# A change to a kernel

A Trainium2 kernel in Tile. Each change is traced through the code before it is run; then its result is given, and at the end why.

## The inputs

From the reference program:

~~~python
D_MODEL = 1024
BATCH = 1
SEQ = 256
DEPTH = 2
MEM_LEN = 256
EPS = 1e-6
D_FF = 2816
CONV_WIDTH = 3
CONV_CH = D_MODEL // 2
SWA_HEADS = 8
SWA_KV_HEADS = 2
SWA_HEAD_DIM = 64
WINDOW = 128
MOBA_HEADS = 8
MOBA_KV_HEADS = 4
MOBA_HEAD_DIM = D_MODEL // MOBA_HEADS
MOBA_BLOCK = 256
MOBA_TOPK = 3
MOBA_Q_CHUNK = 16
REL_BUCKETS = 32
REL_MAX_DIST = 128
REL_HEADS = SWA_HEADS
XA_HEADS = 4
XA_HEAD_DIM = 128
XA_W = XA_HEADS * XA_HEAD_DIM
N_EVEN = (DEPTH + 1) // 2
N_ODD = DEPTH // 2
SWA_Q_W = SWA_HEADS * SWA_HEAD_DIM
SWA_KV_W = SWA_KV_HEADS * SWA_HEAD_DIM
EVEN_IN = 3 * CONV_CH + SWA_Q_W + 2 * SWA_KV_W
EVEN_MIX = CONV_CH + SWA_Q_W
MOBA_Q_W = MOBA_HEADS * MOBA_HEAD_DIM
MOBA_KV_W = MOBA_KV_HEADS * MOBA_HEAD_DIM
ODD_IN = MOBA_Q_W + 2 * MOBA_KV_W
kernel_name = 'hybrid_shortconv_swa_moba_macaron'
_drawn_inputs = setup_inputs
def setup_inputs(seed: int = 0) -> dict:
    key = jax.random.key(seed)
    ks = jax.random.split(key, 32)
    f32 = jnp.float32
    def w(k, shape, fan_in):
        return jax.random.normal(k, shape, f32) * fan_in ** -0.5
    def gain(k, shape):
        return 1.0 + 0.02 * jax.random.normal(k, shape, f32)
    return {
        'x': jax.random.normal(ks[0], (BATCH, SEQ, D_MODEL), f32),
        'mem': jax.random.normal(ks[1], (BATCH, MEM_LEN, D_MODEL), f32),
        'ffn1_norm': gain(ks[2], (DEPTH, D_MODEL)),
        'ffn1_w_gate': w(ks[3], (DEPTH, D_MODEL, D_FF), D_MODEL),
        'ffn1_w_up': w(ks[4], (DEPTH, D_MODEL, D_FF), D_MODEL),
        'ffn1_w_down': w(ks[5], (DEPTH, D_FF, D_MODEL), D_FF),
        'mix_norm': gain(ks[6], (DEPTH, D_MODEL)),
        'ev_w_in': w(ks[7], (N_EVEN, D_MODEL, EVEN_IN), D_MODEL),
        'ev_conv_w': w(ks[8], (N_EVEN, CONV_WIDTH, CONV_CH), CONV_WIDTH),
        'ev_sinks': 0.5 * jax.random.normal(ks[9], (N_EVEN, SWA_HEADS), f32),
        'ev_w_out': w(ks[10], (N_EVEN, EVEN_MIX, D_MODEL), EVEN_MIX),
        'od_w_in': w(ks[11], (N_ODD, D_MODEL, ODD_IN), D_MODEL),
        'od_w_out': w(ks[12], (N_ODD, MOBA_Q_W, D_MODEL), MOBA_Q_W),
        'rel_bias': 0.2 * jax.random.normal(ks[13], (REL_BUCKETS, REL_HEADS), f32),
        'xa_norm': gain(ks[14], (DEPTH, D_MODEL)),
        'xa_w_q': w(ks[15], (DEPTH, D_MODEL, XA_W), D_MODEL),
        'xa_w_kv': w(ks[16], (DEPTH, D_MODEL, 2 * XA_W), D_MODEL),
        'xa_w_o': w(ks[17], (DEPTH, XA_W, D_MODEL), XA_W),
        'mem_norm': gain(ks[18], (D_MODEL,)),
        'ffn2_norm': gain(ks[19], (DEPTH, D_MODEL)),
        'ffn2_w_gate': w(ks[20], (DEPTH, D_MODEL, D_FF), D_MODEL),
        'ffn2_w_up': w(ks[21], (DEPTH, D_MODEL, D_FF), D_MODEL),
        'ffn2_w_down': w(ks[22], (DEPTH, D_FF, D_MODEL), D_FF),
        'final_norm': gain(ks[23], (D_MODEL,)),
    }
def setup_inputs(seed=0):
    import zlib
    import numpy as np
    out = dict(_drawn_inputs(seed))
    spreads = {}
    factors = {'ffn1_norm': 4.157,
     'ev_sinks': 5.402,
     'xa_norm': 8.0,
     'mem_norm': 8.0,
     'ffn2_norm': 6.158,
     'final_norm': 2.901}
    for name, (base, spread) in spreads.items():
        noise = np.random.default_rng([zlib.crc32(name.encode()), seed]).standard_normal(out[name].shape)
        drawn = base * np.exp(spread * noise) if base else spread * noise
        out[name] = __import__('jax').numpy.asarray(drawn.astype(out[name].dtype))
    for name, factor in factors.items():
        out[name] = (out[name] * factor).astype(out[name].dtype)
    return out
~~~

## The kernel

This version passes the check below. Parts that the changes do not touch are left out, as marked.

~~~python
import heapq
import math
from collections import deque
from contextlib import ExitStack
from itertools import chain
import numpy as np
import concourse.bacc as bacc
import concourse.bass as bass
import concourse.tile as tile
from concourse import mybir
from concourse.bass_utils import run_bass_kernel_spmd
from concourse.masks import make_identity
# ... lines 13 to 18 left out
DRAM = bass.MemoryType.DRAM
P = 128
D = 1024
KT = D // P
S = 256
FF = 2816
FT = FF // P
# ... lines 26 to 32 left out
BLK = 8
CHUNK = 16
SIDE = 4
FIRST = KT * SIDE
STEP = S + KT + SIDE * P
NTILES = 4 * (2 * KT * FT + FT * KT) + KT * 18 + KT * KT + KT * 16 + KT * KT + 2 * (KT * 12 + 4 * KT)
CHUNKS = (NTILES - FIRST) // CHUNK
SEVEN = 12
# ... lines 41 to 50 left out
class Stream:
    AHEAD_BLOCKS = 4
    AHEAD_CHUNKS = 3
    BUFS = 5
    def __init__(self, nc, pool, first, src):
        self.nc, self.pool, self.first, self.src = nc, pool, first, src
        self.taken = 0
        self.order, self.place = [], []
        self.sums = {}
        self.raw, self.split = {}, {}
# ... lines 61 to 65 left out
        self.part = None
        self.pin = None
    def _raw(self):
        return self.pool.tile([P, CHUNK * P], F32, name="raw", bufs=4)
    def load_first(self):
        rows = []
        for k in range(KT):
# ... lines 73 to 75 left out
            cuts = (0, S + KT + P, STEP) if k == 0 else (0, STEP)
# ... lines 77 to 97 left out
    def begin(self):
# ... lines 99 to 101 left out
        hi = self.pool.tile([P, BLK * P], F32R, name="whi", bufs=self.BUFS)
        lo = self.pool.tile([P, BLK * P], F32R, name="wlo", bufs=self.BUFS)
# ... lines 104 to 107 left out
        return hi, lo, self.sums[v]() if v in ADDED else self.raw[c], left, right
    def piece(self, block, i, j):
        hi, lo, raw, left, right = block
        o = left + i * P if i < BLK // 2 else right + (i - BLK // 2) * P
        src, at = raw[:, o:o + (j - i) * P], slice(i * P, j * P)
# ... lines 113 to 123 left out
    def fill(self):
# ... lines 125 to 129 left out
        cuts = (0, BLK // 2, BLK) if self.fine else (0, BLK)
# ... lines 131 to 135 left out
    def take(self, name, layer, row, col, n=1, rows=1, other=None):
        i = self.taken
        self.taken += n
        for k in range(n if name else 0):
            at = k % 2 * P
            tile = ((name, layer, row, col + k * P, 1) if n == 1 else
                    ((name, other)[k // 2], layer, row, col + at, 1) if other else
                    (name, layer, row, col + 2 * at + k // 2, 2) if rows == 1 else
                    (name, layer, row + at, col + k // 2, 2))
            if i + k < FIRST:
                self.order.append(tile)
            else:
                v, o = divmod(i + k - FIRST, CHUNK)
                self.place.append((self.ring(v), o, tile))
        b, o = divmod(i, BLK)
        assert o + n <= BLK and n in (1, 4)
        self._load_to(self.chunk_of(b)[0] + 1 + self.AHEAD_CHUNKS)
        self._due_to(b + 1 + self.AHEAD_BLOCKS)
        while self.n_split <= b:
            self.fill()
        if self.part and self.n_split == b + 1 and o + n > BLK // 2:
            self.step()
        hi, lo = self.split[b]
        return hi[:, o * P:(o + n) * P], lo[:, o * P:(o + n) * P]
class Order:
# ... lines 161 to 164 left out
    def after(self, delay, fn, cost):
        heapq.heappush(self.tasks, (self.t + delay, self.n, fn, cost))
        self.n += 1
    def run(self, fillers):
        fillers = deque(fillers)
        while self.tasks or fillers:
            if self.tasks and self.tasks[0][0] <= self.t:
                self._task()
                continue
            ready = fillers[0][0]() if fillers else math.inf
            if ready <= self.t or (fillers and not self.tasks):
                _, fn, cost = fillers.popleft()
                self.t = max(self.t, ready if ready < math.inf else self.t)
                self.t += cost
                fn()
            elif self.tasks and self.tasks[0][0] <= ready:
                self.t = self.tasks[0][0]
                self._task()
            else:
                self.t = ready
    def _task(self):
        _, _, fn, cost = heapq.heappop(self.tasks)
# ... lines 187 to 190 left out
def paired(t):
    return t.rearrange("p (b a) -> p a b", b=2)
# ... lines 193 to 196 left out
class Split:
    def __init__(self, t):
        v = t.rearrange("p (b m a) -> p b m a", b=2, m=2)
        self.v, self.hi, self.lo = v, v[:, :, 0], v[:, :, 1]
        self.both = paired(t)
        self.high, self.low = self.both[:, :P], self.both[:, P:]
def build(nc, tc, ctx, a):
    consts = ctx.enter_context(tc.tile_pool(name="consts", bufs=1))
    wpool = ctx.enter_context(tc.tile_pool(name="wpool", bufs=1))
    act = ctx.enter_context(tc.tile_pool(name="act", bufs=1))
    psum = ctx.enter_context(tc.tile_pool(name="psum", bufs=1, space=PSUM))
    dram = ctx.enter_context(tc.tile_pool(name="dram", bufs=1, space=DRAM))
    def acc_tile():
        return psum.tile([P, 512], F32, name="acc", bufs=4)
    def sc_tile():
        return psum.tile([P, 512], F32, name="sc", bufs=2)
    def tr_tile():
        return psum.tile([P, 512], F32, name="tr", bufs=2)
# ... lines 215 to 218 left out
    def p2():
        return act.tile([P, 512], F32R, name="p2", bufs=4)
# ... lines 221 to 224 left out
    ws = Stream(nc, wpool, a["w0"], a["w"])
# ... lines 226 to 237 left out
    for _ in range(WARM):
# ... lines 239 to 252 left out
        n.waiting = []
        n.keep = keep
        return n
    def normed_tile(n, k, src, stream=None, g=None, on_dve=False):
# ... lines 257 to 262 left out
        nc.vector.scalar_tensor_tensor(x2.lo, halves(src), g, x2.hi.bitcast(F32), op0=ALU.mult, op1=ALU.subtract)
# ... lines 264 to 282 left out
    def norm_scale(n, delay=2300, unpin=False, wide=True, turn=True):
        def sums():
            pt = tr_tile()
            ms = act.tile([P, 2], F32, name="ms", bufs=2)
            for t in range(2):
                part = n.acc[:, t * P:(t + 1) * P]
# ... lines 289 to 314 left out
    def when_scaled(n, fn):
        if n.ready:
            fn()
        else:
            n.waiting.append(fn)
    def mm(ps, w, x2, start, stop):
        nc.tensor.matmul(ps, w[0], x2.both, start=start, stop=False)
        nc.tensor.matmul(ps[:, :S], w[1], x2.high, start=False, stop=stop)
    def mm_narrow(ps, w, x2, start, stop):
        nc.tensor.matmul(ps[:, :S], w[0], x2.high, start=start, stop=False)
        nc.tensor.matmul(ps[:, :S], w[0], x2.low, start=False, stop=False)
        nc.tensor.matmul(ps[:, :S], w[1], x2.high, start=False, stop=stop)
    def join(out, ps):
        nc.scalar.activation(halves(out), unpaired(ps[:, S:]), AF.Copy)
        nc.vector.tensor_tensor(halves(out), unpaired(ps[:, :S]), halves(out), op=ALU.add)
        return out
    def copied(out, ps):
        nc.scalar.activation(halves(out), unpaired(ps[:, :S]), AF.Copy)
        return out
    def group(name, layer, c, n, evac, scaled=True):
        cell = []
        def part(ks):
            def go():
                if ks[0] == 0:
                    cell.append(acc_tile())
                ps = cell[0]
                for k in ks:
                    mm_narrow(ps, ws.take(name, layer, k * P, c), n.x[k], k == 0, k == KT - 1)
                if ks[-1] == KT - 1:
                    src = unpaired(ps[:, :S])
                    if not scaled:
                        evac(src)
                        return
                    if not n.ready:
                        src = halves(w1())
                        nc.scalar.activation(src, unpaired(ps[:, :S]), AF.Copy)
                    when_scaled(n, lambda: evac(src))
            return always, go, len(ks) * 327
        return [part(range(4)), part(range(4, 8))]
    def group_tok(name, layer, c, n, evac):
        ps = []
        def part(ks):
            def go():
                if ks[0] == 0:
                    ps.extend(acc_tile() for _ in range(2))
                for k in ks:
                    wh, wl = (paired(w) for w in ws.take(name, layer, k * P, c, 4))
# ... lines 362 to 369 left out
        return [part(range(k, k + 2)) for k in range(0, KT, 2)]
    def add_to_x(j, part, nxt):
        nc.vector.tensor_tensor(halves(x[:, j]), part, halves(x[:, j]), op=ALU.add)
        normed_tile(nxt, j, x[:, j], x)
    def split_into(x2, src):
        nc.scalar.activation(x2.hi, src, AF.Copy)
        nc.vector.tensor_tensor(x2.lo, src, x2.hi.bitcast(F32), op=ALU.subtract)
        return x2
    def h_tile():
        return Split(act.tile([P, 2 * S], F32R, name="h", bufs=FT))
    def split_tile(src):
        return split_into(h_tile(), src)
    def split_all(parts):
        for hi, _, src in parts:
            nc.scalar.activation(hi, src, AF.Copy)
        for hi, lo, src in parts:
            nc.vector.tensor_tensor(lo, src, hi.bitcast(F32), op=ALU.subtract)
    def to_tokens(tok, k):
        t = act.tile([P, 2 * S], F32, name="q2", bufs=2)
        tc.keep_in_program_order(nc.vector.transpose(t.rearrange("q (a g j) -> q g a j", a=4, g=4),
                                                     x[:, k:k + 2].rearrange("p k (u a i) -> p (k u) a i", u=2, a=4)))
        tc.keep_in_program_order(nc.sync.dma_start(tok[k // 2], t))
    def placed(at):
        return [at + o // 2 + i for i, o in enumerate(PLACES)]
    def quarters(which, layer):
        at, here = placed(AT[which, layer]), RING + 2 * list(AT).index((which, layer))
        return [a["w"][c] for c in (here, here + 1, ws.ring(at[2]), ws.ring(at[4]))]
    bases = {}
    def load_bases(which, layer, pin):
        w11, w12, w21, w22 = quarters(which, layer)
        bases[which, layer] = tiles = [act.tile([P, CHUNK * P], F32, name=name, bufs=1) for name in ("k2", "bias")]
        for t, w in zip(tiles, (w11, w12)):
            ins = nc.gpsimd.dma_start(t, w)
            if pin:
                tc.keep_in_program_order(ins)
        tc.keep_in_program_order(nc.gpsimd.dma_start(tiles[1], w22, accum_op=ALU.add))
    def ffn(which, layer, n, nxt, first=False, last=False):
# ... lines 407 to 409 left out
        def turned_back(f0, s, c):
            t = act.tile([P, 8 * c * 32], F32, name=(("v", "kT", "v", "k2", "kT", "v") if sevens else ("v", "k2") * 3)[f0 // 4], bufs=1)
            to = t.rearrange("p (b u c i) -> p u c b i", b=4, u=2, c=c)
            for u in range(2):
                nc.vector.transpose(to[:, u], s[u].rearrange("p (c b j) -> p c b j", c=c, b=4))
            d = dram.tile([P, 8 * c * 32], F32, name="turn", bufs=2)
# ... lines 416 to 419 left out
            back = t.rearrange("p (a u c i) -> p c u a i", a=4, u=2, c=c)
            def split():
                for i in range(c):
                    h[f0 + i] = x2 = h_tile()
                    hi, lo = (m.rearrange("p u (a i) -> p u a i", a=4) for m in (x2.hi, x2.lo))
                    tc.keep_in_program_order(nc.scalar.activation(hi, back[:, i], AF.Copy))
                    tc.keep_in_program_order(nc.vector.tensor_tensor(lo, back[:, i], hi.bitcast(F32), op=ALU.subtract))
            pe.after({0: 34000, 4: 34000, 8: 28000, SEVEN: 30000}.get(f0, 26000) if sevens else
                     28000 if f0 < FT // 4 * 4 - 4 else 22000, split, 0)
        def rows_of(name, c, bank, evac, other=None):
            ps = []
            def part(ks):
                def go():
                    if ks[0] == 0:
                        ps.extend(bank() for _ in range(2))
                    for k in ks:
                        wh, wl = (paired(w) for w in ws.take(name, layer, k * P, c, 4, other=other))
# ... lines 437 to 445 left out
            return [part(range(k, k + 2)) for k in range(0, KT, 2)]
        def hidden(f0):
            state = {}
            def r(u):
                return n.rcol[:, u:u + 1]
            def gated(ps):
                state["s"] = [w2() for _ in range(2)]
                for u in range(2):
                    nc.scalar.activation(state["s"][u], ps[u], AF.Silu, scale=r(u))
            def product(ps):
                for u, t in enumerate(state["s"]):
                    nc.vector.scalar_tensor_tensor(t, ps[u], r(u), t, op0=ALU.mult, op1=ALU.mult)
                turned_back(f0, state["s"], 4)
            def both(ps):
                ts = [w2()[:, :S] for _ in range(2)]
                for u, t in enumerate(ts):
# ... lines 462 to 469 left out
        def seven(f0, at):
            w11, w12, w21, w22 = quarters(which, layer)
            at = placed(at)
            for i, name in enumerate((gate, up)):
                for p in range(4):
                    for k in range(4):
                        ws.place.append((RING + 2 * list(AT).index((which, layer)) + i, 4 * p + k,
# ... lines 477 to 479 left out
            def add(t, w):
                tc.keep_in_program_order(nc.gpsimd.dma_start(t, w, accum_op=ALU.add))
                done.append(id(t))
# ... lines 483 to 490 left out
            def scaled(k):
                if k % 2 == 0:
                    sides["x", k // 2] = act.tile([P, 2, S], F32, name="p2", bufs=4)
                tc.keep_in_program_order(nc.scalar.activation(sides["x", k // 2][:, k % 2], x[:, k], AF.Copy,
                                                              scale=col(n.key, k)))
            def side(i):
                sides["t", i] = t = w2()
                for j in range(2):
                    at = slice(2 * j, 2 * j + 2)
                    k0, k1, q0, q1 = (sides["x", j + 2 * q][:, :, u * P:(u + 1) * P] for q in range(2) for u in range(2))
                    ahead = sides["t", 2 * (i - 2)].rearrange("p (k s) -> p k s", k=4)[:, at] if i > 1 else None
                    x0, x1, op = ((k0, k1, ALU.subtract), (q1, k1, ALU.subtract),
                                  (q1, ahead, ALU.add), (q0, ahead, ALU.subtract))[i]
                    out = t.rearrange("p (k s) -> p k s", k=4)[:, at]
                    tc.keep_in_program_order(nc.vector.tensor_tensor(out, x0, x1, op=op))
                hi, lo = (act.tile([P, 512], F32R, name="h", bufs=FT) for _ in range(2))
                nc.scalar.activation(hi, t, AF.Copy)
                nc.vector.tensor_tensor(lo, t, hi.bitcast(F32), op=ALU.subtract)
                for p in range(4):
                    sides[p, i] = [m[:, p * P:(p + 1) * P] for m in (hi, lo)]
            for k in range(KT):
                pe.after(4000+1000*k, lambda k=k: scaled(k), 0)
            for i, d in enumerate((13000,17500,22000,26500)):
                pe.after(d, lambda i=i: side(i), 0)
# ... lines 515 to 520 left out
            def product(left, evac, name=None, row=0):
                def go():
                    ps = tr_tile()
                    for p in range(4):
                        wh, wl = (paired(w) for w in ws.take(name, layer, row + p * P, f0 * P, 4))
# ... lines 526 to 532 left out
            def part(q, u):
# ... lines 534 to 537 left out
            def q1(ps):
                nc.scalar.activation(keep("q1"), ps, AF.Copy)
                add(one, w12)
            def q7(ps):
                nc.scalar.activation(keep("q7"), ps, AF.Copy)
                add(two, w11)
                pe.after(18000, lambda: add(two, w21), 0)
            def q5(ps):
                nc.scalar.activation(keep("q5"), ps, AF.Copy)
                add(one, w22)
            def q3(ps):
                nc.scalar.activation(keep("q3"), ps, AF.Copy)
# ... lines 550 to 553 left out
            def q6(ps):
                u2, u3, t = kept["q1"], kept["q7"], kept["q5"]
                tt(u2, u2, ps, op=ALU.subtract)
                tt(u3, u3, u2, op=ALU.add)
                tt(u2, u2, t, op=ALU.add)
                stt(t, t, -1.0, u3, op0=ALU.mult, op1=ALU.subtract)
                tt(u2, kept["q3"], u2, op=ALU.subtract)
# ... lines 561 to 567 left out
            return [product(part(0, 0), q1), product(mixed(0), q7), product(part(1, 0), q2, gate, 4 * P),
                    product(mixed(1), q5), product(mixed(3), q3, up, 4 * P), product(mixed(2), q6),
                    product(part(1, 1), q4)]
        def have(ks):
            return lambda: math.inf if any(h[k] is None for k in ks) else 0.0
        def down(j, ks, cell):
            def go():
                if ks[0] == 0:
                    cell.append((sc_tile if j in (4, 5) else acc_tile)())
                ps = cell[0]
                ws.fine = j == KT - 1
                for k in ks:
                    w = ws.take(f"{which}_w_down", layer, k * P, j * P)
                    (mm_narrow if ws.fine else mm)(ps, w, h[k], k == 0, k == FT - 1)
                if ks[-1] == FT - 1:
                    for part in (ps[:, :S],) if ws.fine else (ps[:, :S], ps[:, S:]):
                        nc.vector.scalar_tensor_tensor(halves(x[:, j]), unpaired(part), 0.5, halves(x[:, j]),
                                                       op0=ALU.mult, op1=ALU.add)
                    normed_tile(nxt, j, x[:, j], x)
                ws.flush()
            return have(ks), go, len(ks) * 327
        def downs():
            cells = [[] for _ in range(KT)]
            cuts = (0, SEVEN, FT // 4 * 4, FT) if sevens else (0, FT // 4 * 4 - 4, FT // 4 * 4, FT)
            return ([down(j, range(*cut), cells[j]) for cut in zip(cuts, cuts[1:]) for j in range(4)] +
                    [down(j, range(FT), cells[j]) for j in range(4, KT)])
        def down_tok():
            late = 2 * (ws.BUFS - 1)
            pss, got, mean = {}, {}, [EPS, EPS]
            def part(fs, *regions):
                c = regions[0][1] // 512
                def go():
                    for f in fs:
                        if (f, c) not in got:
                            got[f, c] = ws.take(f"{which}_w_down", layer, f * P, c * 512, 4)
                        for reg in regions:
# ... lines 604 to 607 left out
                            wh, wl = (paired(w)[:, (c0 - c * 512) // 2:(c1 - c * 512) // 2] for w in got[f, c])
# ... lines 609 to 612 left out
                    if fs[-1] == FT - 1:
                        for u, c0, c1 in regions:
                            pe.after(0 if c else 15000, lambda u=u, at=slice(c0, c1), ps=pss[u, c0, c1]: evac_tok(u, at, ps), 0)
                return have(fs), go, sum(len(fs) * (c1 - c0) * 654 // 512 for _, c0, c1 in regions)
            def evac_tok(u, at, ps):
                xtok = back["y"]
# ... lines 619 to 632 left out
                cuts = (0, 384, 704, D)
                nc.scalar.activation(xtok[:, u, :cuts[1]], xtok[:, u, :cuts[1]], AF.Copy, scale=r)
                nc.scalar.dma_start(out[:, :cuts[1]], xtok[:, u, :cuts[1]])
                for i, j in zip(cuts[1:], cuts[2:]):
                    nc.vector.tensor_scalar(xtok[:, u, i:j], xtok[:, u, i:j], r, None, op0=ALU.mult)
                    nc.sync.dma_start(out[:, i:j], xtok[:, u, i:j])
            end = range(FT - late, FT)
            right = ((0, 512, D), (1, 512, 768), (1, 768, D))
            return [part(range(i, i + 2), (0, 0, 512), (1, 0, 512)) for i in range(0, FT, 2)] + [
                part(range(FT - late), *right)] + [part(end, reg) for reg in right]
        if first:
            for k in range(KT):
                pe.after(12000 + 1800 * (k // 2), lambda k=k: squares(n, k, x), 0)
        norm_scale(n, 18900 if first else 7500 if sevens else 2300, unpin=True, turn=not first, wide=False)
        if last:
            gfin = []
            tok, back = dram.tile([KT // 2, P, 2 * S], F32, name="tok"), {}
            def from_tokens():
                t = act.tile([P, 2 * D], F32, name="bias", bufs=1)
                for b in range(4):
                    tc.keep_in_program_order(nc.gpsimd.dma_start(
# ... lines 654 to 656 left out
                def natural(k):
                    y = back["y"] = back.get("y") or act.tile([P, 2, D], F32, name="k2", bufs=1)
                    for u in range(2):
                        tc.keep_in_program_order(nc.scalar.activation(
                            y[:, u, k * P:(k + 1) * P].rearrange("q (p j) -> q p j", p=4), v[:, u, k // 2, k % 2], AF.Copy))
                for k in range(KT):
                    pe.after(28000+700*k, lambda k=k: natural(k), 0)
            def last_factors():
                gfin.extend(act.tile([P, 512], F32, name="p2", bufs=4) for _ in range(2))
                src = a["final_norm"]
                for i, g in enumerate(gfin):
                    tc.keep_in_program_order(nc.sync.dma_start(
                        g, bass.AP(tensor=src.tensor, offset=src.offset + i * 512, ap=[[0, P], [1, 512]])))
            pe.after(125000, last_factors, 0)
            for k in range(0, KT, 2):
                pe.after(16000 + 9000 * (k // 2), lambda k=k: to_tokens(tok, k), 0)
            pe.after(114500, from_tokens, 0)
        at = AT.get((which, layer))
        groups = [f0 for f0 in range(0, FT, 4) if at is None or f0 != SEVEN]
        ups = [f for f0 in groups for f in hidden(f0)]
        if at is not None:
            if which == "ffn2":
                load_bases(which, layer, False)
            if not layer:
                pe.after(118000, lambda: load_bases("ffn1", 1, True), 0)
            assert ws.taken == FIRST + at * CHUNK, (ws.taken, at)
            for i, f in enumerate(seven(SEVEN, at)):
                ups.insert(PLACES[i] + i, f)
        pe.run(ups + (down_tok() if last else downs()))
    def small(name):
        return act.tile([P, 2], F32, name=name, bufs=4)
    def normalize(pr, spans, den):
        inv = small("inv")
        nc.vector.reciprocal(inv, den)
        for t, (a0, a1) in enumerate(spans):
            nc.scalar.activation(pr[:, a0:a1], pr[:, a0:a1], AF.Copy, scale=inv[:, t:t + 1])
    CAUSAL = ((0, P), (P, 3 * P))
    FULL = ((0, S), (S, 2 * S))
    def softmax(pss, bias, sink):
        pr = w2()
        neg, den = small("neg"), small("den")
        for t, (a0, a1) in enumerate(CAUSAL):
            view = halves if len(pss[t].shape) == 3 else lambda v: v
            b = bias[:, :] if t else bias[:, P:]
            nc.vector.tensor_tensor_reduce(view(pr[:, a0:a1]), pss[t], view(b), -1.0,
                                           -NEG if sink is None else sink[1], ALU.add, ALU.min, neg[:, t:t + 1])
        for t, (a0, a1) in enumerate(CAUSAL):
            nc.scalar.activation(pr[:, a0:a1], pr[:, a0:a1], AF.Exp, bias=neg[:, t:t + 1], scale=-1.0,
# ... lines 705 to 712 left out
        normalize(pr, CAUSAL, den)
        return pr
    def q2_tile():
        return Split(act.tile([P, 2 * S], F32R, name="q2", bufs=2))
    def attend_all(n, q2, k2, v2, values, done):
        state = {}
        def go_scores():
            ps = state["ps"] = sc_tile()
            for t in range(2):
                out = ps[:, t * S:(t + 1) * S]
                qh, ql = (q2.v[:, t, m] for m in range(2))
                nc.tensor.matmul(out, qh, k2.high, start=True, stop=False)
                nc.tensor.matmul(out, qh, k2.low, start=False, stop=False)
                nc.tensor.matmul(out, ql, k2.high, start=False, stop=True)
            when_scaled(n, soft)
        def soft():
            ps, pr = state["ps"], w2()
# ... lines 730 to 732 left out
            for t, (a0, a1) in enumerate(FULL):
                nc.scalar.activation(halves(pr[:, a0:a1]), unpaired(ps[:, a0:a1]), AF.Exp, bias=neg[:, t:t + 1],
# ... lines 735 to 737 left out
            for t, (a0, a1) in enumerate(FULL):
                r = inv[:, t:t + 1]
                nc.vector.reciprocal(r, den[:, t:t + 1])
                if t == 0:
                    nc.vector.tensor_scalar(pr[:, a0:a1], pr[:, a0:a1], r, None, op0=ALU.mult)
                else:
                    nc.scalar.activation(pr[:, a0:a1], pr[:, a0:a1], AF.Copy, scale=r)
            ws.step()
            state["p"] = pr
            pe.after(4300, go_turn, 450)
        def go_turn():
            if len(turned) > 1:
                pe.after(500, go_turn, 0)
                return
            turned.append(True)
            pt, pr = tr_tile(), state["p"]
            for t in range(2):
                for u in range(2):
                    at = (2 * t + u) * P
                    nc.tensor.transpose(pt[:, at:at + P], pr[:, t * S + u * P:t * S + (u + 1) * P], ident)
            hi, lo = p2(), p2()
            nc.scalar.activation(hi, pt, AF.Copy)
            nc.vector.tensor_tensor(lo, pt, hi.bitcast(F32), op=ALU.subtract)
            ws.step()
            state["pT"] = [m.rearrange("p (b u a) -> p u a b", b=2, u=2) for m in (hi, lo)]
            pe.after(2200, go_weigh, 680)
        def go_weigh():
            if values() > pe.t:
                pe.after(min(values() - pe.t, 1300), go_weigh, 0)
                return
            turned.pop()
            out = tr_tile()[:, :S]
            hi, lo = state["pT"]
            for u in range(2):
                vh, vl = v2(u)
                nc.tensor.matmul(out, vh, hi[:, u], start=u == 0, stop=False)
                nc.tensor.matmul(out, vh, lo[:, u], start=False, stop=False)
                nc.tensor.matmul(out, vl, hi[:, u], start=False, stop=u == 1)
            done(split_tile(unpaired(out)))
# ... lines 777 to 783 stand in the diff
                pe.after(400, go_turn, 0)
                return
            turned.append(True)
            first, last = tr_tile(), tr_tile()
            for s, pr in enumerate(prs):
                for to, at in ((0, 0), (1, 1)):
                    nc.tensor.transpose(first[:, s * S + to * P:s * S + (to + 1) * P], pr[:, at * P:(at + 1) * P], ident)
            for s, pr in enumerate(prs):
                nc.tensor.transpose(last[:, s * P:(s + 1) * P], pr[:, 2 * P:3 * P], ident)
            hi, lo, end = p2(), p2(), p2()
            nc.scalar.activation(hi, first, AF.Copy)
            nc.vector.tensor_tensor(lo, first, hi.bitcast(F32), op=ALU.subtract)
            end = Split(end)
            nc.scalar.activation(end.hi, halves(last[:, :S]), AF.Copy)
            nc.vector.tensor_tensor(end.lo, halves(last[:, :S]), end.hi.bitcast(F32), op=ALU.subtract)
            state["pT"] = (paired(hi), paired(lo)), (end.high, end.low)
            pe.after(1600, go_weigh, 1000)
        def go_weigh():
            turned.clear()
            out = tr_tile()
            for t, (ph, pl) in enumerate(state["pT"]):
                ps = out if t == 0 else out[:, S:]
                vh, vl = v2(t)
                nc.tensor.matmul(ps, vh, ph, start=t == 0, stop=False)
                nc.tensor.matmul(ps, vh, pl, start=False, stop=False)
# ... lines 809 to 815 stand in the diff
            ps = sc_tile()
            for t, (out, kh, kl) in enumerate(((ps[:, :P], k2.hi[:, 0], k2.lo[:, 0]), (ps[:, P:3 * P], k2.high, k2.low))):
                qh, ql = (q2.v[:, t, m] for m in range(2))
                nc.tensor.matmul(out, qh, kh, start=True, stop=False)
                nc.tensor.matmul(out, qh, kl, start=False, stop=False)
                nc.tensor.matmul(out, ql, kh, start=False, stop=True)
            prs.append(softmax([ps[:, :P], unpaired(ps[:, P:3 * P])], bias, None))
        pe.after(1400, go_scores, 680)
    def attend_two(q, k2, v2, biases, sinks, done):
        state = {}
        def go_scores():
            q2 = split_into(q2_tile(), halves(q))
            both = [sc_tile(), sc_tile()]
            for t in range(2):
                ps = both[t][:, :(t + 1) * S]
                kh, kl = (paired(k)[:, :(t + 1) * P] for k in k2)
                qh, ql = (q2.v[:, t, m] for m in range(2))
                nc.tensor.matmul(ps, qh, kh, start=True, stop=False)
                nc.tensor.matmul(ps, qh, kl, start=False, stop=False)
# ... lines 835 to 862 stand in the diff
        return fillers
    line = dram.tile([2, 8, 384], F32, name="line")
    dists = dram.tile([2, P, 8, 384], F32, name="dists")
    def make_bias(behind):
        t = act.tile([8, 768 + BUCKETS + 1], F32, name="kT", bufs=1)
        by, tab = t[:, :768], t[:, 768:]
        nc.gpsimd.tensor_copy(tab[:, :1], behind[:8, :1])
        nc.gpsimd.dma_start(tab, a["table"])
        w, near = 384, S - BUCKETS // 2
        for col, i, j in runs():
# ... lines 873 to 882 left out
    def load_bias(which):
        t = act.tile([P, 8, 256], F32, name="bias", bufs=1)
        src = bass.AP(tensor=dists.tensor, offset=dists.offset + which * P * 8 * 384 + 127,
                      ap=[[8 * 384 - 1, P], [384, 8], [1, 256]])
        tc.keep_in_program_order(nc.gpsimd.dma_start(t, src))
        return t
    made = {}
    def k_groups(name, layer, c, n, k2):
# ... lines 891 to 896 left out
        return [f for h in range(4) for f in group(name, layer, c + h * P, n, evac(h))]
    def v_group(name, layer, c, n, vh, vl):
        def evac(pss):
            for t, ps in enumerate(pss):
                r = n.rcol[:, t:t + 1]
                nc.scalar.activation(vh[:, t], ps, AF.Copy, scale=r)
                nc.vector.scalar_tensor_tensor(vl[:, t], ps, r, vh[:, t].bitcast(F32), op0=ALU.mult, op1=ALU.subtract)
        return group_tok(name, layer, c, n, evac)
    def mem_v_group(layer, half, vh, vl):
        at = slice(half * S, (half + 1) * S)
        ps = []
        def evac(t):
            r = mn.rcol[:, t:t + 1]
            nc.scalar.activation(vh[:, t, at], ps[t], AF.Copy, scale=r)
            nc.vector.scalar_tensor_tensor(vl[:, t, at], ps[t], r, vh[:, t, at].bitcast(F32), op0=ALU.mult, op1=ALU.subtract)
        def part(k0):
            def go():
                if k0 == 0:
                    ps.extend(acc_tile()[:, :S] for _ in range(2))
                w = [[paired(w) for w in ws.take("xa_w_kv", layer, k * P, 512 + half * S, 4, 2)] for k in (k0, k0 + 2)]
# ... lines 917 to 928 left out
        return [part(0), part(4)]
# ... lines 930 to 933 left out
    def kv2_tiles():
        k = act.tile([P, 4 * S], F32R, name="kT", bufs=1)
        for s in range(4):
            r = slice(64 * (1 - s % 2), 64 * (1 - s % 2) + 64)
# ... lines 938 to 940 left out
    def even_mixer(n, nxt, bias, sinks, kv2, extra):
        k2, v2 = kv2
        o = [None] * 8
        def evac_k(t):
            kT = w1()
            nc.vector.tensor_tensor(halves(kT), t, halves(n.rbc), op=ALU.mult)
            for s in range(2):
                r, at = slice(64 * s, 64 * s + 64), slice(s * S, (s + 1) * S)
                nc.scalar.activation(k2[0][r, at], kT[r], AF.Copy)
                nc.vector.tensor_tensor(k2[1][r, at], kT[r], k2[0][r, at].bitcast(F32), op=ALU.subtract)
        def evac_v(t):
            vT = w1()
            nc.vector.tensor_tensor(halves(vT), t, halves(n.rbc), op=ALU.mult)
            def go():
# ... lines 955 to 957 left out
                nc.scalar.activation(v2[0], pt[:, :S], AF.Copy)
                nc.vector.tensor_tensor(v2[1], pt[:, :S], v2[0].bitcast(F32), op=ALU.subtract)
            pe.after(800, go, 150)
        def evac_q(i):
            def fn(t):
                q = w1()
                nc.vector.scalar_tensor_tensor(halves(q), t, 64 ** -0.5, halves(n.rbc), op0=ALU.mult, op1=ALU.mult)
                attend_two(q, k2, lambda t: [v[:, t * P:(t + 1) * P] for v in v2], [bias[:, i], bias[:, i + 4]],
                           [[t[:, h:h + 1] for t in sinks] for h in (i, i + 4)], collector(o, 4 + i))
            return fn
        conv = {}
        def evac_c(c):
            def fn(t):
                conv[c] = act.tile([P, S], F32, name="cg", bufs=1)
                nc.scalar.activation(halves(conv[c]), t, AF.Copy)
            return fn
# ... lines 974 to 976 left out
        def evac_u(c):
            def fn(t):
                u = w1()
                nc.vector.tensor_tensor(halves(u), t, halves(n.rsq), op=ALU.mult)
                cv = act.tile([P, S + 2], F32, name="cv", bufs=2)
                nc.gpsimd.memset(cv[:, :2], 0.0)
                nc.gpsimd.tensor_tensor(cv[:, 2:], u, conv[c], op=ALU.mult)
                conv[c] = cv
            return fn
        def evac_b(c):
            def fn(t):
                cv = conv[c]
                taps = [col("conv", j * 4 + c) for j in range(3)]
                b = w1()
                nc.vector.tensor_tensor(halves(b), t, halves(n.rbc), op=ALU.mult)
                y = w1()
                nc.scalar.activation(y, cv[:, :S], AF.Copy, scale=taps[0])
                nc.vector.scalar_tensor_tensor(y, cv[:, 1:S + 1], taps[1], y, op0=ALU.mult, op1=ALU.add)
                nc.vector.scalar_tensor_tensor(y, cv[:, 2:S + 2], taps[2], y, op0=ALU.mult, op1=ALU.add)
                nc.vector.tensor_tensor(y, y, b, op=ALU.mult)
                collector(o, c)(split_tile(halves(y)))
                ws.flush()
# ... lines 999 to 1009 stand in the diff
    def odd_mixer(n, nxt, bias, extra):
        k2 = [h_tile() for _ in range(4)]
        vh, vl = (act.tile([P, 2, 512], F32R, name=name, bufs=1) for name in ("kT", "v"))
        o = [None] * 8
        prs = [[] for _ in range(4)]
        def evac_q(h):
            c, s = divmod(h, 2)
            def store(out):
                tiles = [h_tile() for _ in range(2)]
                split_all([(t.hi, t.lo, halves(out[:, i])) for i, t in enumerate(tiles)])
                for i, t in enumerate(tiles):
                    collector(o, 2 * c + i)(t)
            def fn(t):
                q = w1()
# ... lines 1024 to 1037 stand in the diff
        def scale():
            n.rs = small("rs")
            nc.vector.tensor_scalar(n.rs, n.rcol, 128 ** -0.5, None, op0=ALU.mult)
        def evac_q(h):
            def fn(t):
                at = slice(h * P, (h + 1) * P)
                attend_all(n, split_into(q2_tile(), t), k2[h], lambda u: (v2[:, 0, u, at], v2[:, 1, u, at]),
                           lambda: made.get((layer, h // 2), math.inf), collector(o, h))
                ws.step()
            return fn
        when_scaled(n, scale)
        norm_scale(n, wide=False, turn=False)
        ws.pin = tc.keep_in_program_order
        f = [group("xa_w_q", layer, h * P, n, evac_q(h), scaled=False) for h in range(4)]
        v = [mem_v_group(layer, i, v2[:, 0], v2[:, 1]) for i in range(2)]
        pe.run(f[0] + f[1] + v[0] + f[2] + f[3] + v[1] + out_proj("xa_w_o", layer, o, nxt, (2, 3)))
# ... lines 1054 to 1056 left out
    for k in range(KT):
# ... lines 1058 to 1060 left out
        cuts = (0, 1, SIDE) if k == 0 else (0, SIDE)
        for i, j in zip(cuts, cuts[1:]):
# ... lines 1063 to 1067 left out
    nxt = xn(("mix_norm", 0))
    early = {}
# ... lines 1070 to 1075 left out
        mem = wpool.tile([P, KT, S], F32, name="raw", bufs=4)
# ... lines 1077 to 1083 left out
    pe.after(30000, biases, 0)
    pe.after(60000, mem_scale, 0)
    pe.after(100000, lambda: early.update(bias=load_bias(0)), 0)
    ffn("ffn1", 0, n, nxt, first=True)
    bias, sinks = early["bias"], (vecs[:, VCOL["sinks"]:VCOL["sinks"] + 8], nsinks)
    def mem_keys(layer):
        k2 = act.tile([P, 4, 2 * S], F32R, name="k2", bufs=1)
        keys[layer] = [Split(k2[:, h]) for h in range(4)]
        pe.after(9000, lambda: [normed_tile(mn, k, m[:, k]) for m in [load_mem()] for k in range(KT)], 0)
        return k_groups("xa_w_kv", layer, 0, mn, keys[layer])
    keys = {}
    n, nxt = nxt, xn(("xa_norm", 0))
    even_mixer(n, nxt, bias, sinks, kv2_tiles(), mem_keys(0))
    n, nxt = nxt, xn(("ffn2_norm", 0))
    memory(0, n, nxt, keys[0])
    n, nxt = nxt, xn(("ffn1_norm", 1))
    ffn("ffn2", 0, n, nxt)
    n, nxt = nxt, xn(("mix_norm", 1))
    pe.after(114000, lambda: early.update(bias=load_bias(1)), 0)
    ffn("ffn1", 1, n, nxt)
    n, nxt = nxt, xn(("xa_norm", 1))
    odd_mixer(n, nxt, early["bias"], mem_keys(1))
    n, nxt = nxt, xn(("ffn2_norm", 1))
    memory(1, n, nxt, keys[1])
    ffn("ffn2", 1, nxt, None, last=True)
    assert len(ws.order) + len(ws.place) == NTILES, (len(ws.order), len(ws.place), NTILES)
    return ws.order, ws.place
def runs():
    n = 255 - np.arange(S)
    exact = BUCKETS // 2
    nf = np.maximum(n, 1).astype(np.float32)
    large = exact + (np.log(nf / np.float32(exact)) / np.float32(math.log(MAX_DIST / exact))
                     * np.float32(BUCKETS - exact)).astype(np.int32)
    bucket = np.where(n < exact, n, np.minimum(large, BUCKETS - 1))
    cuts = [0] + [i for i in range(1, S) if bucket[i] != bucket[i - 1]] + [S]
    return [(BUCKETS - 1 - int(bucket[i]), i, j) for i, j in zip(cuts, cuts[1:])]
def tokens_last(m):
# ... lines 1121 to 1127 stand in the diff
    a["out"] = nc.dram_tensor("out", (S, D), F32, kind="ExternalOutput").ap()
    with tile.TileContext(nc, schedule_with_timeline_sim=True) as tc, ExitStack() as ctx:
        order, place = build(nc, tc, ctx, a)
    heads = np.concatenate([np.r_[i * 64:i * 64 + 64, (i + 4) * 64:(i + 4) * 64 + 64] for i in range(4)])
    cols = np.r_[0:1536, 1536 + heads, 2048:2304]
    rows = np.r_[0:512, 512 + heads]
    w = {k: inp[k] for k in inp if "_w_" in k}
    w["ev_w_in"] = inp["ev_w_in"][:, :, cols]
    w["ev_w_out"] = inp["ev_w_out"][:, rows]
    xT = tokens_last(inp["x"][0])
# ... lines 1138 to 1143 left out
    for i, t in enumerate(order):
# ... lines 1145 to 1165 left out
~~~

## The check

Each version is built for the chip and then run in the instruction-level simulator with its race detector on. The run must end, and the outputs must be finite and agree with the reference within bounds. A version can fail by a data race, a semaphore race, a deadlock, NaN or inf, wrong values, a read of memory that it has not written, or a refusal by the build. The simulator fills memory that was never written with NaN and refuses most reads of bytes that still belong to an earlier tile. Tile gives a tile its slot at its first write; tiles of one tag take their slots in the order in which the code first writes them, while other ready work may be reordered; a deadlock over slots is found when the kernel is built.

## Change 1, to the kernel above

~~~diff
--- before.py
+++ after.py
@@ -777,7 +777,7 @@
             ws.step()
         pe.after(1000, go_scores, 680)
     turned = []
-    def weigh_two(prs, v2, store, delay):
+    def weigh_two(prs, v2, store, delay, by_dma):
         state = {}
         def go_turn():
             if turned:
@@ -809,7 +809,37 @@
                 nc.tensor.matmul(ps, vl, ph, start=False, stop=t == 1)
             store(out.rearrange("p (q s) -> p s q", s=2))
             ws.flush()
-        pe.after(delay, go_turn, 700)
+        def go_blocks():
+            state["t"] = t = act.tile([P, 6 * P], F32, name="pT", bufs=2)
+            to = t.rearrange("p (b n i) -> p n b i", b=4, n=6)
+            for s, pr in enumerate(prs):
+                for out, at in ((to[:, 2 * s:2 * s + 2], slice(0, 2 * P)), (to[:, 4 + s:5 + s], slice(2 * P, 3 * P))):
+                    tc.keep_in_program_order(nc.vector.transpose(out, pr[:, at].rearrange("p (n b j) -> p n b j", b=4, j=32)))
+            d = dram.tile([P, 6 * P], F32, name="pturn", bufs=2)
+            nc.gpsimd.dma_start(d, t)
+            for b in range(4):
+                nc.gpsimd.dma_start(t[32 * b:32 * b + 32].rearrange("j (a x) -> j a x", a=4),
+                                   d.rearrange("(a j) (b x) -> b j a x", a=4, b=4)[b])
+            pe.after(by_dma, go_split, 0)
+        def go_split():
+            back = state["t"].rearrange("p (a n i) -> p n a i", a=4, n=6)
+            hi, lo, end = p2(), p2(), Split(p2())
+            pairs = [(hi.rearrange("p (n a i) -> p n a i", n=4, a=4), lo.rearrange("p (n a i) -> p n a i", n=4, a=4), back[:, :4]),
+                     (*(m.rearrange("p s (a i) -> p s a i", a=4) for m in (end.hi, end.lo)), back[:, 4:])]
+            for h, _, src in pairs:
+                tc.keep_in_program_order(nc.scalar.activation(h, src, AF.Copy))
+            for h, l, src in pairs:
+                tc.keep_in_program_order(nc.vector.tensor_tensor(l, src, h.bitcast(F32), op=ALU.subtract))
+            state["pT"] = (paired(hi), paired(lo)), (end.high, end.low)
+            pe.after(1500, go_weigh_done, 1000)
+        def go_weigh_done():
+            held = list(turned)
+            go_weigh()
+            turned.extend(held)
+        if by_dma:
+            pe.after(delay + 200, go_blocks, 0)
+        else:
+            pe.after(delay, go_turn, 700)
     def attend_causal(q, k2, bias, prs):
         def go_scores():
             q2 = split_into(q2_tile(), halves(q))
@@ -835,28 +865,29 @@
                 nc.tensor.matmul(ps, ql, kh, start=False, stop=True)
             state["p"] = [softmax([ps[:, :(t + 1) * S].rearrange("p (k s) -> p s k", s=2)[:, s] for t, ps in enumerate(both)],
                                   biases[s], sinks[s]) for s in range(2)]
-            weigh_two(state["p"], v2, store, 5600)
+            weigh_two(state["p"], v2, store, 5600, 14000)
         def store(out):
             x2 = h_tile()
             parts = [(slice(64 * s, 64 * s + 64), out[64 * s:64 * s + 64, s]) for s in range(2)]
             split_all([(x2.hi[r], x2.lo[r], halves(src)) for r, src in parts])
             done(x2)
         pe.after(1400, go_scores, 1000)
-    def out_proj(name, layer, o, nxt, early):
+    def out_proj(name, layer, o, nxt, early, order=None):
         n_k = len(o)
+        order = order or range(n_k)
         fillers = []
         for js, cuts in ((range(0, 4), (0, *early, n_k)), (range(4, 8), (0, n_k))):
             ps = {}
-            for part, j in [(range(*cut), j) for cut in zip(cuts, cuts[1:]) for j in js]:
+            for part, j in [(order[slice(*cut)], j) for cut in zip(cuts, cuts[1:]) for j in js]:
                 def ready(part=part):
                     got = [o[k] for k in part]
                     return math.inf if any(g is None for g in got) else max(g[1] for g in got)
                 def go(j=j, part=part, ps=ps):
-                    if part[0] == 0:
+                    if part[0] == order[0]:
                         ps[j] = acc_tile()
                     for k in part:
-                        mm_narrow(ps[j], ws.take(name, layer, k * P, j * P), o[k][0], k == 0, k == n_k - 1)
-                    if part[-1] == n_k - 1:
+                        mm_narrow(ps[j], ws.take(name, layer, k * P, j * P), o[k][0], k == order[0], k == order[-1])
+                    if part[-1] == order[-1]:
                         add_to_x(j, unpaired(ps[j][:, :S]), nxt)
                         ws.flush()
                 fillers.append((ready, go, len(part) * 327))
@@ -999,11 +1030,13 @@
             return fn
         W = "ev_w_in"
         f = group(W, 0, 2048, n, evac_k) + group(W, 0, 2176, n, evac_v)
-        for i in range(4):
-            f += group(W, 0, 1536 + i * P, n, evac_q(i))
+        q = [group(W, 0, 1536 + i * P, n, evac_q(i)) for i in range(4)]
+        g = []
         for c in range(4):
-            f += group(W, 0, 512 + c * P, n, evac_c(c), scaled=False) + group(W, 0, 1024 + c * P, n, evac_u(c))
-            f += group(W, 0, c * P, n, evac_b(c))
+            g += [group(W, 0, 512 + c * P, n, evac_c(c), scaled=False), group(W, 0, 1024 + c * P, n, evac_u(c)),
+                  group(W, 0, c * P, n, evac_b(c))]
+        for t in (q[0], *g[:2], q[1], *g[2:5], q[2], *g[5:8], q[3], *g[8:]):
+            f += t
         when_scaled(n, square_scale)
         norm_scale(n)
         pe.run(f + extra + out_proj("ev_w_out", 0, o, nxt, ()))
@@ -1024,14 +1057,14 @@
                 nc.vector.scalar_tensor_tensor(halves(q), t, 128 ** -0.5, halves(n.rbc), op0=ALU.mult, op1=ALU.mult)
                 attend_causal(q, k2[c], bias[:, h], prs[c])
                 if s == 1:
-                    weigh_two(prs[c], lambda t: [v[:, t, c * P:(c + 1) * P] for v in (vh, vl)], store, 6600)
+                    weigh_two(prs[c], lambda t: [v[:, t, c * P:(c + 1) * P] for v in (vh, vl)], store, 6600, (11000,0,0,0)[c])
             return fn
         W = "od_w_in"
         f = k_groups(W, 0, 1024, n, k2) + v_group(W, 0, 1536, n, vh, vl)
         for h in range(8):
             f += group(W, 0, h * P, n, evac_q(h))
         norm_scale(n)
-        pe.run(f + extra + out_proj("od_w_out", 0, o, nxt, (6,)))
+        pe.run(f + extra + out_proj("od_w_out", 0, o, nxt, (2, 4, 6)))
     def memory(layer, n, nxt, k2):
         o = [None] * 4
         v2 = act.tile([P, 2, 2, 512], F32R, name="bias", bufs=1)
@@ -1121,7 +1154,7 @@
     return np.ascontiguousarray(m.reshape(S, KT, P).transpose(2, 1, 0))
 def kernel(**inputs):
     inp = {k: np.asarray(v) for k, v in inputs.items()}
-    nc = bacc.Bacc("TRN2", target_bir_lowering=False, num_devices=1)
+    nc = bacc.Bacc("TRN2", target_bir_lowering=False, num_devices=1, dynamic_dma_scratch_size=8192)
     shapes = {"w0": (KT, P, STEP), "w": (CHUNKS, P, CHUNK * P), "xT": (P, KT, S), "memT": (P, KT, S), "vecs": (P, NVEC), "final_norm": (1, D),
               "table": (8, BUCKETS + 1)}
     a = {k: nc.dram_tensor(f"in_{k}", s, F32, kind="ExternalInput").ap() for k, s in shapes.items()}
~~~

### Trace

**Step 1. The hunks.**
- `weigh_two` gains `by_dma`. `go_blocks` adds tag `pT` (2 × 3072 B per partition), DRAM tag `pturn` (bufs 2), DVE transposes and five gpsimd DMAs. `go_split` takes three `p2` tiles (bufs 4). `go_weigh_done` wraps `go_weigh`, which takes one `tr` bank (bufs 2), and preserves `turned`.
- `attend_two` passes 14000. `out_proj` gains `order`.
- `even_mixer` reorders the q groups among the convolution groups.
- `odd_mixer` passes `(11000,0,0,0)[c]`, so only pair 0 goes by DMA. Its cuts become (2, 4, 6).
- `dynamic_dma_scratch_size=8192`.

**Step 2. Is the block transpose right?** `to = t.rearrange("p (b n i) -> p n b i", b=4, n=6)` with 32×32 transposes gives t[32A+j, 192b+32n+i] = pr[32A+i, 128n+32b+j]. The read-back fills t[32b+j, 192a+x] from d[32a+j, 192b+x], so t[32b+j, 192a+32n+i] = pr[32a+i, 128n+32b+j]. `back` reads "p (a n i) -> p n a i": partition is the key, a,i the query. That is the full transpose. Index n = 2s+to equals `first[:, s * S + to * P...]`, and n = 4+s equals `last[:, s * P...]`. The values agree with `go_turn`.

**Step 3. DMA order and shapes.** `d` is written from `t`, then read back into `t`. Both are Tile tiles, so the RAW on `d` puts the four reads after the whole write, which also covers the WAR on `t`. The six column blocks and the four partition groups cover all of `t`. `tensor_tensor` sees at most three free dims ([n, a, i]), as `turned_back` already uses. No PSUM operand goes to gpsimd.

**Step 4. Space.** `pT` adds 6144 B per partition. The Trainium skill, on its SBUF page, puts the DMA-descriptor scratch at 16 KiB per partition; setting 8192 would give back 8192 B. The growth is covered, though the total cannot be formed from the printed lines.

**Step 5. `out_proj`.** `order` is `range(8)`; `order[slice(0, 2)]` is range(0, 2). With cuts (0,2,4,6,8), `ps[j]` is opened for j = 0..3 in the first part, which makes four `acc` banks of four, as (6,) did. `k == order[0]` is k = 0 and `order[-1]` is 7. Start and stop flags are unchanged per j. All groups come earlier in the filler list, so no other filler wants a bank between. This closes.

**Step 6. `even_mixer` order.** The list is q0, g0, g1, q1, g2–g4, q2, g5–g7, q3, g8–g11: all 12 g entries once. `take` records placement in call order, so the weights follow. Within each c the order stays c, u, b. `conv[c]` is made by `evac_c` and used by u and b of the same c; g2 (b of 0) comes after q1 and before g3. This closes.

**Step 7. `pT` and `p2` in `even_mixer`.** A group costs 8 × 327 = 2616. The q groups end about 7848, 10464 and 10464 apart, before task costs. Blocks are then at 0, 7848, 18312 and 28776; splits 14000 later. At 18312 split 0 (14000) is already written, so two `pT` tiles suffice. Each split is weighed about 1500 later, long before the next split, so at most three `p2` tiles are live. No `go_turn` occurs here, and `tr` is free for `out`.

**Step 8. `p2` and `tr` in `odd_mixer`: can pair 0's split overlap another pair's turn?** Pair 0 goes through `go_split`, pairs 1–3 through `go_turn`. `go_split` never looks at `turned`, and `go_turn` only waits on `if turned:`, which pair 0 does not set. Nothing in the code keeps them apart, so the clock of `Order.run` decides. Let time 0 be the evacuation of q1; each half group costs 1308, a score task 680. `_task`'s body is partly left out; it is taken to add `cost` to the clock.
- q0 ended at −2616, so score 0 is due at −1216; at −1308 it is not due, and it runs at 0, ending at 680. Score 1 (due 1400) runs at 1988, ending 2668.
- q2 ends at 3976, q3 at 6592. Pair 1's turn is due 6592 + 6600 = 13192.
- Score 2 (due 5376) ends at 7272. Pair 0's blocks (due 6800) run at 7272, so its split is due at 18272.
- Score 3 ends at 9260, q4 at 10568, q5 at 13184. Pair 2's turn is due at 19784.
- Score 4 ends at 13864; pair 1's turn ends at 14564. After a half group (15872), score 5 ends at 16552 and pair 1's weigh at 17552.
- q6 ends at 18860. Pair 0's split runs there; its weigh is due at 20360.
- The next half group ends at 20168. Pair 2's turn (due 19784) is first in the heap, and `turned` is empty. It runs before pair 0's weigh.

The traced order is: split of pair 0, turn of pair 2, weigh of pair 0.

**Step 9. Slots in that order.** Split 0 writes `hi`, `end`, `lo`: three of four `p2` slots. Turn 2 takes both `tr` banks for `first, last`. Then `nc.scalar.activation(hi, first, AF.Copy)` takes the fourth `p2` slot. `nc.vector.tensor_tensor(lo, first, hi.bitcast(F32), ...)` needs a fifth, so it must have a tile of split 0 released.

The last readers of split 0's tiles are the matmuls of `go_weigh` for pair 0. Those write `out = tr_tile()`, a third `tr` tile, which needs `first` or `last` released. `first` is last read by that same `lo` subtraction, and `last` by `end.lo`, whose `end` tile also has no `p2` slot. So `lo` waits for pair 0's matmuls and they wait for `lo`. Reordering cannot help, since first writes within `p2` and within `tr` keep code order.

**Step 10. How firm is the order?** Blocks run no earlier than 6800, so pair 0's weigh is due no earlier than 19300. The turn at 19784 precedes it once blocks and split lag together by more than 484; the traced lag is 472 at the blocks and 588 at the split. Shifting the phase by leaving out score 0's late run puts the blocks at 7900 and the split at 20168, immediately followed by the turn, with the weigh due at 21668: the same order. If the turn came first instead, it would hold its three slots, release `tr`, and no cycle would form. The unseen task lines leave some doubt.

**Step 11. Other riskier points.** `held = list(turned)` keeps pair 2 marked during pair 0's weigh, so `turned` is consistent; it does nothing for the slots. The DMA read-back closes by Step 3.

**Step 12. Forecast.** Data layout, placement, accumulation flags and space give no fault. The one finding is the circular wait between `p2` (4) and `tr` (2) in `odd_mixer`, which the build should find as a deadlock over slots.

Verdict before the run: it deadlocks (chance of passing: 17 in 100).

### Result

The version deadlocked.

~~~text
DeadlockException: Deadlock detected!
Tile tr_7555 (needed by I-7556, InstMatmult from kernel.py::807) is waiting for a slot of tag 'tr' (without tag= or offset=, a tile's tag is its name) of pool 'psum' (bufs=2); all of that tag's slots are held by tr_7515, tr_7516.
Tile p2_7524 (needed by I-7527, InstTensorTensor from kernel.py::795) is waiting for a slot of tag 'p2' (without tag= or offset=, a tile's tag is its name) of pool 'act' (bufs=4); all of that tag's slots are held by p2_7495, p2_7496, p2_7497, p2_7523.
Tile k2_8681 (needed by I-8683, InstDMACopy from kernel.py::402) is waiting for a slot of tag 'k2' (without tag= or offset=, a tile's tag is its name) of pool 'act' (bufs=1); all of that tag's slots are held by k2_6845.
Tile raw_7995 (needed by I-7996, InstDMACopy from kernel.py::92) is waiting for a slot of tag 'raw' (without tag= or offset=, a tile's tag is its name) of pool 'wpool' (bufs=4); all of that tag's slots are held by raw_7681, raw_7781, raw_7834, raw_7922.
Tile whi_7874 (needed by I-7876, InstActivation from kernel.py::113) is waiting for a slot of tag 'whi' (without tag= or offset=, a tile's tag is its name) of pool 'wpool' (bufs=5); all of that tag's slots are held by whi_7643, whi_7752, whi_7756, whi_7760, whi_7870.
If the tiles on a line above must be live at the same time, raise bufs= for their tag or give some of them another tag.
  line 1162, in kernel: with tile.TileContext(nc, schedule_with_timeline_sim=True) as tc, ExitStack() as ctx:
~~~

## Trying a fix

Steps 8 and 9 found it: p2_7495 to p2_7497 belong to pair 0's split, p2_7523 and p2_7524 to the next turn's `hi` and `lo`, tr_7515 and tr_7516 to its `first` and `last`, and tr_7555 to pair 0's `out`. The split must take `turned` until its weigh.

~~~diff
--- before.py
+++ after.py
@@ -823,4 +823,8 @@
             pe.after(by_dma, go_split, 0)
         def go_split():
+            if turned:
+                pe.after(400, go_split, 0)
+                return
+            turned.append(True)
             back = state["t"].rearrange("p (a n i) -> p n a i", a=4, n=6)
             hi, lo, end = p2(), p2(), Split(p2())
@@ -832,9 +836,5 @@
                 tc.keep_in_program_order(nc.vector.tensor_tensor(l, src, h.bitcast(F32), op=ALU.subtract))
             state["pT"] = (paired(hi), paired(lo)), (end.high, end.low)
-            pe.after(1500, go_weigh_done, 1000)
-        def go_weigh_done():
-            held = list(turned)
-            go_weigh()
-            turned.extend(held)
+            pe.after(1500, go_weigh, 1000)
         if by_dma:
             pe.after(delay + 200, go_blocks, 0)
~~~

A turn can no longer be written between a split and its weigh, nor a split between a turn and its weigh, so `out` never waits for a turn that needs the split's `p2` slots. In `even_mixer` the splits lie far enough apart to leave the order unchanged. In `odd_mixer` pair 2's turn moves behind pair 0's weigh, which keeps its two score tiles longer beside score 6's. The unprinted `w2` count and a fault hidden later in the build remain risks. Chance of passing: 80 in 100.

The patched version passed the check.

The run confirms that holding `turned` from split to weigh removes the circle, and no hidden fault appeared; the patched version was not run on a chip. The patch cures the fault and gives up the overlap of pair 0's split with another pair's turn, even with the turn first, which step 10 calls harmless. "The split must take `turned`" is too strong: with space, more `p2` slots would also break the circle.

## Why change 1 failed

The rule that decides the case is stated with the check: tiles of one tag are first written in code order, so a tile that waits for its slot cannot be overtaken by a later one of that tag. Before the change every pair of `odd_mixer` met `if turned:` and set the lock before taking tiles, and `turned.clear()` stood only in `go_weigh`.

On a chip. The build stops while the instructions are being ordered, so no program exists and nothing reaches a chip.

The trace in hindsight. The forecast was right, by the right cause. Steps 8 and 9 decided it, and the message bears out their holders and waiting instructions.

The deciding figures of step 8 hold when recounted: split at 18860, weigh due 20360, turn due 19784 and run at 20168. So does the margin of 484 in step 10.

Step 8 assumed how the left-out lines of `_task` add `cost`. The message fits the resulting order of split, turn and weigh, though it names no pair. Step 4 could form no space total; the patched version was built and passed, so the space suffices.

To carry over. When a second path takes tiles from tags that a first path guards with a lock, check that it takes the lock before its first tile, and run the issue clock to see whether the two paths' tiles interleave until each holds what the other needs.
